# A change to a kernel

A Trainium2 kernel in Tile. Each change is traced through the code before it is run; then its result is given, and at the end why.

## The inputs

From the reference program:

~~~python
D_MODEL = 2048
BATCH = 1
SEQ = 256
DEPTH = 2
N_BRANCH = 4
BRANCH_W = D_MODEL // 4
RET_HEADS = 4
RET_DK = BRANCH_W // (2 * RET_HEADS)
RET_DV = BRANCH_W // RET_HEADS
RET_CHUNK = 128
ROPE_BASE = 10000.0
S5_GROUP = 16
S5_GROUPS = BRANCH_W // S5_GROUP
S5_STATE = 64
GLA_HEADS = 4
GLA_DK = BRANCH_W // (2 * GLA_HEADS)
GLA_DV = BRANCH_W // GLA_HEADS
GLA_RANK = 16
GLA_GATE_TEMP = 16.0
GLA_CHUNK = 16
POOL_WINDOWS = (2, 4, 8, 16)
POOL_GROUP = BRANCH_W // len(POOL_WINDOWS)
POOL_PAD = max(POOL_WINDOWS)
D_FF = 5504
CONV_W = 3
EPS = 1e-6
IN_SIZES = (
    RET_HEADS * RET_DK, RET_HEADS * RET_DK, RET_HEADS * RET_DV, BRANCH_W,
    BRANCH_W,
    GLA_HEADS * GLA_DK, GLA_HEADS * GLA_DK, GLA_HEADS * GLA_DV, BRANCH_W, GLA_RANK,
    BRANCH_W,
    N_BRANCH * D_MODEL,
)
N_IN = sum(IN_SIZES)
kernel_name = 'hybrid_gated_parallel_mixer'
~~~

The reference program's inputs, by name, type and shape:

~~~text
x: float32 [1, 256, 2048]
positions: int32 [1, 256]
norm_mix_g: float32 [2, 2048]
w_in: float32 [2, 2048, 12304]
s5_a_re: float32 [2, 32, 64]
s5_a_im: float32 [2, 32, 64]
s5_log_dt: float32 [2, 32]
s5_b_re: float32 [2, 32, 64, 16]
s5_b_im: float32 [2, 32, 64, 16]
s5_c_re: float32 [2, 32, 16, 64]
s5_c_im: float32 [2, 32, 16, 64]
s5_d: float32 [2, 512]
s5_w_glu: float32 [2, 512, 512]
gla_w_gate: float32 [2, 16, 256]
gla_b_gate: float32 [2, 256]
pool_w: float32 [2, 4, 128, 128]
pool_scale: float32 [2, 512]
w_branch: float32 [2, 4, 512, 2048]
w_out: float32 [2, 2048, 2048]
norm_ffn_g: float32 [2, 2048]
w_up: float32 [2, 2048, 11008]
conv_w: float32 [2, 3, 11008]
conv_b: float32 [2, 11008]
w_down: float32 [2, 5504, 2048]
final_g: float32 [2048]
~~~

## The kernel

This version passes the check below. Parts that the changes do not touch are left out, as marked.

~~~python
import math
from contextlib import ExitStack, contextmanager
from types import SimpleNamespace
import numpy as np
import concourse.bass as bass
from concourse import mybir
from concourse._compat import with_exitstack
F32 = mybir.dt.float32
F32R = mybir.dt.float32r
I32 = mybir.dt.int32
U8 = mybir.dt.uint8
AF = mybir.ActivationFunctionType
ALU = mybir.AluOpType
D = 2048
T = 256
DEPTH = 2
KD = D // 128
FF = 5504
KF = FF // 128
NIN = 12304
EPS = 1e-6
MAGIC = 12582912.0
CHUNK = 1024
C_RQ, C_RV, C_RG, C_SU, C_GQ, C_GV, C_GG, C_GR, C_PU, C_GATE = (
    0, 512, 1024, 1536, 2048, 2560, 3072, 3584, 3600, 4112)
VEC = {}
# ... lines 27 to 32 left out
NVEC = _n
CON = {}
# ... lines 35 to 39 left out
NCON = _n
NMSK = 512 + 7 * 256
NOSYNC = mybir.DependencyInfo(mybir.DependencyClass.NoSync, mybir.DependencyReason.DATA)
POOL_WIN = (2, 4, 8, 16)
C2PI = 6.283185307179586
PI_A = 6.28125
PI_B = float(np.float32(np.round((C2PI - PI_A) * 2.0 ** 21) / 2.0 ** 21))
PI_C = float(np.float32(C2PI - PI_A - PI_B))
# ... lines 48 to 51 left out
WLIM = 0.4999998
def constants():
    c = np.zeros((128, NCON), np.float32)
    def put(name, v):
        o, w = CON[name]
        c[:, o:o + w] = v
# ... lines 58 to 69 left out
    put("inv", np.tile(inv.astype(np.float32), 4)[:, None])
# ... lines 71 to 74 left out
    tt = np.arange(T, dtype=np.float64)[None, :]
    dec = []
# ... lines 77 to 84 left out
    for lv in range(7):
        L = 1 << lv
# ... lines 87 to 90 left out
def colmajor(v):
    v = np.asarray(v)
    n = v.shape[-1] // 128
    return np.ascontiguousarray(np.swapaxes(v.reshape(v.shape[:-1] + (n, 128)), -1, -2))
# ... lines 95 to 103 left out
    vec = np.zeros((DEPTH, 128, NVEC), np.float32)
    def put(name, v):
        o, w = VEC[name]
        vec[:, :, o:o + w] = v
# ... lines 108 to 121 left out
    sB = np.zeros((DEPTH, 128, 2, 4, 128), np.float32)
    sC = np.zeros((DEPTH, 128, 2, 16, 32), np.float32)
# ... lines 124 to 134 left out
def trunk(ctx: ExitStack, tc, d, outT, dbg=None):
    nc = tc.nc
    tc.cur_priority = 1000000
    PS = bass.MemoryType.PSUM
    MM = dict(skip_group_check=True)
    cpool = ctx.enter_context(tc.tile_pool(name="cpool", bufs=1))
    xpool = ctx.enter_context(tc.tile_pool(name="xpool", bufs=1))
    rawp = ctx.enter_context(tc.tile_pool(name="rawp", bufs=3))
    hip = ctx.enter_context(tc.tile_pool(name="hip", bufs=3))
    lop = ctx.enter_context(tc.tile_pool(name="lop", bufs=3))
    sm = ctx.enter_context(tc.tile_pool(name="sm", bufs=2))
    P = SimpleNamespace()
    @contextmanager
    def narrow(l):
        with ExitStack() as pools:
            for name in ("sp", "mp") if l == 0 else ("mp", "sp"):
                p = pools.enter_context(tc.tile_pool(name=f"{name}{l}", bufs=2, space=PS, reuse_waits="tile"))
                if name == "mp":
                    P.main = p
                else:
                    P.small = lambda tag="ps", sp=p: sp.tile([128, 512], F32, tag=tag, name=tag)
            yield
    @contextmanager
    def wide(l):
        with tc.tile_pool(name=f"mw{l}", bufs=4, space=PS, reuse_waits="tile") as P.main:
            P.small = lambda: P.main.tile([128, 2, 512], F32, tag="mp", name="ps")[:, 0, :]
            yield
    @contextmanager
    def later(delta):
        p = tc.cur_priority
        tc.cur_priority = p + delta
        yield
        tc.cur_priority = p
    con = cpool.tile([128, NCON], F32, name="con")
    with later(200):
        nc.scalar.dma_start(con, d["con"])
    msk = cpool.tile([128, NMSK], U8, name="msk")
    def C(name):
        o, w = CON[name]
        return con[:, o:o + w]
    ident, ones = C("ident"), C("ones")
    hpool = ctx.enter_context(tc.tile_pool(name="hpool", bufs=1))
    dpool = ctx.enter_context(tc.tile_pool(name="dpool", bufs=1, space=bass.MemoryType.DRAM))
    h = hpool.tile([128, KD, T], F32, tag="h", name="h")
    hsrc = d["xT"].rearrange("(k p) t -> p k t", p=128)
    def load_h(b):
        nc.sync.dma_start(h[:, 4 * b:4 * b + 4], hsrc[:, 4 * b:4 * b + 4])
    tt = nc.vector.tensor_tensor
    ts = nc.vector.tensor_scalar
    stt = nc.vector.scalar_tensor_tensor
    act = nc.scalar.activation
    ptt = nc.gpsimd.tensor_tensor
    pts = nc.gpsimd.tensor_scalar
    anchor = [None]
    def order(then):
        tc.add_manual_dep(then.ins, anchor[0].ins.name, NOSYNC, reason="order")
        return then
    def prio(offset=4000):
        return tc.high_priority(offset=offset)
    side = []
    def start(gen, wait=0):
        side.append([wait, gen])
    def pump():
        for s in list(side):
            s[0] -= 1
            if s[0] < 0:
                try:
                    s[0] = next(s[1]) - 1
                except StopIteration:
                    side.remove(s)
    def finish():
        while side:
            pump()
    def psmall():
        return P.small()
    def split(hi, lo, src):
        i = nc.scalar.copy(hi, src)
        tt(lo, src, hi.bitcast(F32), op=ALU.subtract)
        return i
    def split_scaled(hi, lo, src, c):
        nc.scalar.mul(hi, src, c)
        stt(lo, src, c, hi.bitcast(F32), op0=ALU.mult, op1=ALU.subtract)
    def vecs(l):
        v = sm.tile([128, NVEC], F32, tag="vec", name="vec")
        (nc.sync if l == 0 else nc.scalar).dma_start(v, d["vec"][l])
        def V(name, i=None, n=1):
            o, w = VEC[name]
            return v[:, o:o + w] if i is None else v[:, o + i:o + i + n]
        return V
    def load(kn, parts):
        w = sum(ap.shape[1] for ap in parts)
        raw = rawp.tile([128, CHUNK // w, w], F32, tag="raw", name="raw")
        n = 0
        for ap in parts:
            nc.sync.dma_start(raw[:, :kn, n:n + ap.shape[1]], ap.rearrange("(k p) n -> p k n", p=128))
            n += ap.shape[1]
        hi = hip.tile([128, CHUNK // w, w], F32R, tag="hi", name="hi")
        lo = lop.tile([128, CHUNK // w, w], F32R, tag="lo", name="lo")
        with prio():
            anchor[0] = split(hi[:, :kn], lo[:, :kn], raw[:, :kn])
        return hi, lo, n
    def mm_ws(kt, rows, X):
        ps = P.main.tile([128, 4, T], F32, tag="mp", name="mp")
        for c in range(0, kt, 2):
            hi, lo, n = load(2, rows(c * 128, (c + 2) * 128))
            for k in range(2):
                kk = c + k
                for j in range(n // 128):
                    sl = slice(j * 128, (j + 1) * 128)
                    for i, (a, b) in enumerate(((hi, 0), (hi, 1), (lo, 0))):
                        nc.tensor.matmul(ps[:, j, :], a[:, k, sl], X[:, kk, b, :],
                                         start=(kk == 0 and i == 0 and j % 2 == 0),
                                         stop=(kk == kt - 1 and i == 2), **MM)
            pump()
        return ps
    def mm_wide(kt, rows, X, step=2):
        pss = []
        for c in range(0, kt, step):
            kn = min(step, kt - c)
            hi, lo, n = load(kn, rows(c * 128, (c + kn) * 128))
            if c == 0:
                pss = [P.main.tile([128, 2, 2, T], F32, tag="mp", name="mp") for _ in range(n // 256)]
            for k in range(kn):
                kk = c + k
                for j in range(n // 128):
                    sl = slice(j * 128, (j + 1) * 128)
                    ps = pss[j // 2][:, j % 2]
                    nc.tensor.matmul(ps.rearrange("p a t -> p (a t)"), hi[:, k, sl],
                                     X[:, kk].rearrange("p a t -> p (a t)"),
                                     start=(kk == 0), stop=(kk == kt - 1), **MM)
                    nc.tensor.matmul(ps[:, 0], lo[:, k, sl], X[:, kk, 0, :],
                                     start=False, stop=(kk == kt - 1), **MM)
            pump()
        return pss
    def mm_xs(kt, rows, X):
        ps = P.main.tile([128, 2, 512], F32, tag="mp", name="mp")
        for c in range(0, kt, 2):
            hi, lo, n = load(2, rows(c * 128, (c + 2) * 128))
            for k in range(2):
                kk = c + k
                for j in range(2):
                    sl = slice(j * 128, (j + 1) * 128)
                    for i, (a, b) in enumerate(((0, hi), (0, lo), (1, hi))):
                        nc.tensor.matmul(ps[:, j, :], X[:, kk, a, sl], b[:, k, :],
                                         start=(kk == 0 and i == 0),
                                         stop=(kk == kt - 1 and i == 2), **MM)
            pump()
        return ps
    def norm_start():
        return sm.tile([128, T], F32, tag="ss", name="ss")
    def norm_part(b, h, ss, g, X):
        for k in range(4 * b, 4 * b + 4):
            if X is not None:
                with prio(3930 - 8 * k):
                    split_scaled(X[:, k, 0], X[:, k, 1], h[:, k, :], g[:, k:k + 1])
            with prio(3900 if b == 3 else 3800):
                if k == 0:
                    act(ss, h[:, k, :], AF.Square)
                else:
                    sq = sm.tile([128, T], F32, tag="sq", name="sq")
                    act(sq, h[:, k, :], AF.Square)
                    (tt if b == 3 else ptt)(ss, ss, sq, op=ALU.add)
    def residual(h, b, pss):
        with prio():
            for i, ps in enumerate(pss):
                m = slice(4 * b + 2 * i, 4 * b + 2 * i + 2)
                for a in range(2):
                    tt(h[:, m], h[:, m], ps[:, :, a], op=ALU.add)
    def norm_end(ss, R):
        ps = psmall()
        for t in range(2):
            nc.tensor.matmul(ps[:, t:t + 1], ss[:, t * 128:(t + 1) * 128], ones[:, 0:1],
                             start=True, stop=True, **MM)
        with prio():
            ms = sm.tile([128, 2], F32, tag="ms", name="ms")
            ts(ms, ps[:, 0:2], 1.0 / D, EPS, op0=ALU.mult, op1=ALU.add)
            R.r = sm.tile([128, 2], F32, tag="rc", name="rc")
            ptt(R.r, ms, C("mhalf")[:, 0:2], op=ALU.pow)
            dg = sm.tile([128, 2, 128], F32, tag="dg", name="dg", bufs=1)
            for t in range(2):
                ts(dg[:, t], ident, R.r[:, t:t + 1], None, op0=ALU.mult)
        yield 1
        ps2 = psmall()
        for t in range(2):
            nc.tensor.matmul(ps2[:, t * 128:(t + 1) * 128], ones, dg[:, t], start=(t == 0),
                             stop=True, **MM)
        with prio():
            R.rb = sm.tile([128, T], F32, tag="rb", name="rb")
            nc.scalar.copy(R.rb, ps2[:, :T])
    cosr = cpool.tile([128, T], F32, name="cosr")
    sinr = cpool.tile([128, T], F32, name="sinr")
    def rotary_tables(pool):
        pi = pool.tile([128, T], I32, tag="s_v", name="posi")
        nc.scalar.dma_start(pi, d["pos"])
        ang = pool.tile([128, T], F32, tag="s_k", name="ang")
        order(nc.vector.tensor_copy(ang, pi))
        ts(ang, ang, C("inv"), None, op0=ALU.mult)
        k = pool.tile([128, T], F32, tag="s_v", name="kk")
        ts(k, ang, INV2PI, MAGIC, op0=ALU.mult, op1=ALU.add)
        ts(k, k, MAGIC, None, op0=ALU.subtract)
        for c in (PI_A, PI_B, PI_C):
            stt(ang, k, -c, ang, op0=ALU.mult, op1=ALU.add)
        ts(ang, ang, -3.1415925, 3.1415925, op0=ALU.max, op1=ALU.min)
        act(sinr, ang, AF.Sin)
        act(cosr, ang, AF.Sin, scale=0.5)
        act(cosr, cosr, AF.Square)
        ts(cosr, cosr, -2.0, 1.0, op0=ALU.mult, op1=ALU.add)
    def bc(ap, n):
        return ap.unsqueeze(1).to_broadcast([128, n, T])
    def branch_tiles(pool):
        return pool.tile([128, 4, 2, T], F32R, tag="br", name="br", bufs=3)
    def head_out(pool, ops, sg, r, br):
        st = pool.tile([128, 8, 6], F32, tag="hst", name="hst", bufs=1)
        mv = pool.tile([128, 8, 2], F32, tag="hmv", name="hmv", bufs=1)
        for t in range(2):
            for i in range(4):
                nc.vector.bn_stats(st[:, 4 * t + i, :], ops[t][:, i * 128:(i + 1) * 128])
        for i in range(8):
            nc.vector.bn_aggr(mv[:, i, :], st[:, i, :])
        ve = pool.tile([128, 8], F32, tag="hve", name="hve", bufs=1)
        ts(ve, mv[:, :, 1], EPS, None, op0=ALU.add)
        rs = pool.tile([128, 8], F32, tag="hrs", name="hrs", bufs=1)
        ptt(rs, ve, C("mhalf")[:, 0:8], op=ALU.pow)
        y = pool.tile([128, 2, 512], F32, tag="k4", name="hy", bufs=6)
        for t in range(2):
            ts(rs[:, 4 * t:4 * t + 4], rs[:, 4 * t:4 * t + 4], r[:, t:t + 1], 0.5,
               op0=ALU.mult, op1=ALU.mult)
            for i in range(4):
                ts(y[:, t, i * 128:(i + 1) * 128], ops[t][:, i * 128:(i + 1) * 128],
                   mv[:, 4 * t + i, 0:1], rs[:, 4 * t + i:4 * t + i + 1],
                   op0=ALU.subtract, op1=ALU.mult)
        tt(y, y, sg, op=ALU.mult)
        yield 8
        for i in range(4):
            if i % 2 == 0:
                ps = psmall()
            for t in range(2):
                o = (i % 2) * T + t * 128
                nc.tensor.transpose(ps[:, o:o + 128], y[:, t, i * 128:(i + 1) * 128], ident)
            if i % 2 == 1:
                s = ps[:, :].rearrange("p (a t) -> p a t", a=2)
                split(br[:, i - 1:i + 1, 0], br[:, i - 1:i + 1, 1], s)
                yield 1
    def silu_gate(pool, ps, r):
        sg = pool.tile([128, 2, 512], F32, tag="k4", name="sg", bufs=6)
        rh = sm.tile([128, 2], F32, tag="rh", name="rh")
        ts(rh, r, 0.5, None, op0=ALU.mult)
        with prio():
            for t in range(2):
                act(sg[:, t], ps[:, t], AF.Tanh, scale=rh[:, t:t + 1])
                stt(sg[:, t], sg[:, t], 1.0, ps[:, t], op0=ALU.add, op1=ALU.mult)
        return sg
    def retention(pool, qk, rv, sg, r, br):
        rot = pool.tile([128, 4, T], F32, tag="k4", name="rot", bufs=6)
# ... lines 389 to 393 left out
            p3 = ps[:, :].rearrange("p (a t) -> p a t", a=2)
            tt(rot[:, 2 * a:2 * a + 2], p3, bc(sinr, 2), op=ALU.mult)
        tt(qk, qk, bc(cosr, 4), op=ALU.mult)
        ptt(rot, rot, qk, op=ALU.add)
        yield 4
        dec = pool.tile([128, 4, T], F32, tag="k4", name="dec", bufs=6)
        nc.scalar.dma_start(dec, d["decay"].rearrange("p (h t) -> p h t", h=4))
        P1 = pool.tile([128, 4, T], F32, tag="k4", name="P1", bufs=6)
        P2 = pool.tile([128, 4, 128], F32, tag="k2", name="P2", bufs=4)
        for a in range(2):
            pss = [psmall(), psmall()]
            for o, sc, t0 in ((0, slice(0, 128), 0), (T, slice(128, T), 128)):
                for j, ps in enumerate(pss):
                    b = slice(64 * j, 64 * j + 64)
                    nc.tensor.matmul(ps[:, o:o + T - t0], rot[b, 2 + a, sc], rot[b, a, t0:T],
                                     start=(o == 0), stop=True, **MM)
            for j, ps in enumerate(pss):
                tt(P1[:, 2 * a + j], ps[:, 0:T], dec[:, 2 * a + j, :], op=ALU.mult)
                tt(P2[:, 2 * a + j], ps[:, T:384], dec[:, 2 * a + j, 0:128], op=ALU.mult)
            yield 2
        ops = [psmall(), psmall()]
        for hd in range(4):
            e = slice(hd * 128, (hd + 1) * 128)
            nc.tensor.matmul(ops[0][:, e], P1[:, hd, 0:128], rv[:, 0, e], start=True, stop=True, **MM)
            nc.tensor.matmul(ops[1][:, e], P1[:, hd, 128:T], rv[:, 0, e], start=True, stop=False, **MM)
            nc.tensor.matmul(ops[1][:, e], P2[:, hd], rv[:, 1, e], start=False, stop=True, **MM)
        yield from head_out(pool, ops, sg, r, br)
    def gla(pool, l, V, qk, grT, gv, sg, r, br):
        wg = pool.tile([32, 256], F32, tag="k1", name="wg", bufs=1)
        for i in range(2):
            nc.scalar.dma_start(wg[16 * i:16 * i + 16], d["gla_w_gate"][l])
        ps = psmall()
        for a in range(2):
            nc.tensor.matmul(ps[:, a * T:(a + 1) * T], wg[:, a * 128:(a + 1) * 128], grT,
                             start=(a == 0), stop=True, **MM)
        Pm = pool.tile([128, 2 * T], F32, tag="k2", name="gP", bufs=4)
        Sm = pool.tile([128, 2 * T], F32, tag="k2", name="gS", bufs=4)
        for a in range(2):
            s = slice(a * T, (a + 1) * T)
            ts(Pm[:, s], ps[:, s], V("gb", a), 0.0, op0=ALU.add, op1=ALU.min)
            act(Sm[:, s], ps[:, s], AF.Abs, bias=V("gb", a))
        act(Sm, Sm, AF.Exp, scale=-1.0)
        act(Sm, Sm, AF.Ln, bias=1.0)
        tt(Pm, Pm, Sm, op=ALU.subtract)
        yield 4
        nc.gpsimd.memset(Sm, 0.0)
        A = pool.tile([128, 2, 512], F32, tag="k4", name="gA", bufs=6)
        nc.gpsimd.memset(A, 0.0)
        A2 = pool.tile([128, 2, T], F32, tag="k2", name="gA2", bufs=4)
        F = pool.tile([128, 2 * T], F32, tag="k2", name="gF", bufs=4)
        mo = 0
        pss = [psmall(), psmall()]
        for i in range(4):
            a, t = i // 2, slice((i % 2) * 128, (i % 2) * 128 + 128)
            for j, ps in enumerate(pss):
                b = slice(64 * j, 64 * j + 64)
                nc.tensor.matmul(ps[:, i * 128:(i + 1) * 128], qk[b, 2 + a, t], qk[b, a, t],
                                 start=True, stop=True, **MM)
        for j, ps in enumerate(pss):
            nc.vector.copy_predicated(A[:, j, :], msk[:, 0:512], ps[:, :])
        mo = 512
        q2 = qk[:, 0:2, :].rearrange("p a t -> p (a t)")
        k2 = qk[:, 2:4, :].rearrange("p a t -> p (a t)")
        for lv in range(8):
            L = 1 << lv
            def half(x, i):
                return x.rearrange("p (b c) -> p b c", c=2 * L)[:, :, i * L:(i + 1) * L]
            act(half(F, 0), half(Sm, 0), AF.Exp, scale=1.0 / 16)
            act(half(F, 1), half(Pm, 1), AF.Exp, scale=1.0 / 16)
            X = pool.tile([128, 2, T], F32, tag="k2", name="gX", bufs=4)
# ... lines 464 to 467 left out
            if lv < 7:
                nb = 2 * T // (2 * L)
                def blk(x):
                    return x.rearrange("p (b c) -> p b c", c=L)
                pss = [psmall(), psmall()]
# ... lines 473 to 477 left out
                for j, ps in enumerate(pss):
                    nc.vector.copy_predicated(half(A[:, j, :], 1), blk(msk[:, mo:mo + 256]), half(ps, 1))
                mo += 256
                def total(x, i):
                    return x.rearrange("p (b c) -> p b c", c=2 * L)[
                        :, :, (i + 1) * L - 1:(i + 1) * L].to_broadcast([128, nb, L])
                tt(half(Sm, 0), half(Sm, 0), total(Pm, 1), op=ALU.add)
                tt(half(Pm, 1), half(Pm, 1), total(Pm, 0), op=ALU.add)
            else:
                pss = [psmall(), psmall()]
                for a in range(2):
                    for j, ps in enumerate(pss):
                        b = slice(64 * j, 64 * j + 64)
                        nc.tensor.matmul(ps[:, a * 128:(a + 1) * 128], X[b, a, 0:128],
                                         X[b, a, 128:T], start=True, stop=True, **MM)
                for j, ps in enumerate(pss):
                    nc.vector.tensor_copy(A2[:, j, :], ps[:, 0:T])
        yield 2
        ops = [psmall(), psmall()]
        for hd in range(4):
            j, a = hd % 2, hd // 2
            e = slice(hd * 128, (hd + 1) * 128)
            a0 = 2 * a * 128
            nc.tensor.matmul(ops[0][:, e], A[:, j, a0:a0 + 128], gv[:, 0, e], start=True, stop=True, **MM)
            nc.tensor.matmul(ops[1][:, e], A2[:, j, a * 128:(a + 1) * 128], gv[:, 0, e],
                             start=True, stop=False, **MM)
            nc.tensor.matmul(ops[1][:, e], A[:, j, a0 + 128:a0 + 256], gv[:, 1, e],
                             start=False, stop=True, **MM)
        yield from head_out(pool, ops, sg, r, br)
    def pooling(pool, l, V, ps, rb, br):
        pw = pool.tile([128, 4, 128], F32, tag="k2", name="pw", bufs=4)
        nc.scalar.dma_start(pw, d["pool_w"][l])
        A = pool.tile([128, 4, 16 + T], F32, tag="k4", name="poA", bufs=6)
        B = pool.tile([128, 4, 16 + T], F32, tag="k4", name="poB", bufs=6)
        p = pool.tile([128, 4, T], F32, tag="k4", name="pop", bufs=6)
        with prio():
            tt(p, ps, bc(rb, 4), op=ALU.mult)
        nc.gpsimd.memset(A[:, :, 0:16], 0.0)
        nc.gpsimd.memset(B[:, :, 0:16], 0.0)
        W = 16 + T
        nc.gpsimd.tensor_copy(A[:, :, 16:], p)
        src, dst = A, B
        for g in range(4):
            s = 1 << g
            ptt(dst[:, g:, s:], src[:, g:, s:], src[:, g:, :W - s], op=ALU.add)
            tab = C("ptab")[:, 16 * g:16 * g + 16]
            ptt(dst[:, g, 16:32], dst[:, g, 16:32], tab, op=ALU.mult)
            nc.gpsimd.tensor_scalar(dst[:, g, 32:], dst[:, g, 32:], 1.0 / POOL_WIN[g], None, op0=ALU.mult)
            ptt(p[:, g, :], dst[:, g, 16:], p[:, g, :], op=ALU.subtract)
            src, dst = dst, src
        yield 24
        for a in range(2):
            po = psmall()
            o = [po[:, i * T:(i + 1) * T] for i in range(2)]
            for i in range(2):
                g = 2 * a + i
                nc.tensor.matmul(o[i], pw[:, g, :], p[:, g, :], start=(i == 0), stop=True, **MM)
            for i in range(2):
                g = 2 * a + i
                split_scaled(br[:, g, 0], br[:, g, 1], o[i], V("pscale", g))
    def s5_params(pool, l, V):
        sC = pool.tile([128, 2, 16, 32], F32, tag="s5t", name="sC", bufs=1)
        nc.scalar.dma_start(sC, d["sC"][l])
        sB = pool.tile([128, 2, 4, 128], F32, tag="sB", name="sB", bufs=1)
        nc.scalar.dma_start(sB, d["sB"][l])
        qs = pool.tile([128, 64, 16], F32, tag="qs", name="qs", bufs=1)
        cnt = [0]
        def t16():
            cnt[0] += 1
            return qs[:, cnt[0] - 1, :]
        def o2(a, b, op, out=None):
            out = t16() if out is None else out
            ptt(out, a, b, op=op)
            return out
        def o1(a, s1, op0, s2=None, op1=None, out=None):
            out = t16() if out is None else out
            if s2 is None:
                pts(out, a, s1, None, op0=op0)
            else:
                pts(out, a, s1, s2, op0=op0, op1=op1)
            return out
        M, S, AD = ALU.mult, ALU.subtract, ALU.add
        are, aim = V("are"), V("aim")
        dt = t16()
        order(ptt(dt, C("e"), V("ldt"), op=ALU.pow))
        mag = o2(C("e"), o2(are, dt, M), ALU.pow)
        th = o2(aim, dt, M)
# ... lines 565 to 582 left out
        order(act(sn, w, AF.Sin, scale=C2PI))
        cs = t16()
        order(act(cs, w, AF.Sin, scale=C2PI / 2))
# ... lines 586 to 593 left out
        cf = pool.tile([128, 2, 16, 32], F32, tag="cf", name="cf", bufs=1)
# ... lines 595 to 604 left out
    def s5(pool, outer, l, V, su, R):
        sB, cf, mag, fh, fl = (yield from s5_params(pool, l, V))
        io = C("iota")
        M, S, AD = ALU.mult, ALU.subtract, ALU.add
        y = outer.tile([128, 4, T], F32, tag="sy", name="sy", bufs=1)
        def tmp(tag, bufs=1):
            return pool.tile([128, T], F32, tag=tag, name=tag, bufs=bufs)
# ... lines 612 to 645 left out
        def outputs(q, xs):
            py = P.small("pbu")
            for ri in range(2):
                for i, x in enumerate(xs):
                    b = 32 * i
                    nc.tensor.matmul(py[b:b + 32, 0:T], cf[:, ri, 4 * q + i, :], x[ri], start=(ri == 0),
                                     stop=(ri == 1), tile_position=(0, b), **MM)
            stt(y[:, q, :], su[:, q, :], V("sd", q), py[:, 0:T], op0=M, op1=AD)
        xs = []
        for i in range(0, 16, 2):
            pss = [P.small("pbu"), P.small("pbu")]
            for ri in range(2):
                for j, ps in enumerate(pss):
                    q, b = (i + j) // 4, 32 * ((i + j) % 4)
                    nc.tensor.matmul(ps[:, ri * T:(ri + 1) * T], sB[b:b + 32, ri, q, :], su[b:b + 32, q, :],
                                     start=(ri == 0), stop=True, tile_position=(b, 0), **MM)
            xs += [states(i + j, ps) for j, ps in enumerate(pss)]
            yield 5
            if i % 4 == 0 and i > 0:
                outputs(i // 4 - 1, xs[i - 4:i])
            yield 5
        yield 4
        outputs(3, xs[12:16])
        g = pool.tile([128, 4, T], F32, tag="s5t", name="sg5", bufs=1)
        act(g, y, AF.Square)
        ts(g, g, 0.044715, 1.0, op0=M, op1=AD)
        tt(g, g, y, op=M)
        act(g, g, AF.Tanh, scale=math.sqrt(2.0 / math.pi))
        stt(y, g, 1.0, y, op0=AD, op1=M)
        R.yb = branch_tiles(outer)
        split(R.yb[:, :, 0], R.yb[:, :, 1], y)
        R.y = y
    def wcols(w, c0, n):
        return lambda r0, r1: [w[r0:r1, c0:c0 + n]]
    def new_x():
        return xpool.tile([128, KD, 2, T], F32R, tag="x", name="X")
    warm = sm.tile([128, 1], F32, tag="warm", name="warm", bufs=1)
    nc.vector.memset(warm, 0.0)
    act(warm, warm, AF.Tanh)
    ctx.enter_context(tc.manual_schedule(engines={mybir.EngineType.PE}))
    V = vecs(0)
    load_h(0)
    for b in range(1, 4):
        with later(110 + 20 * b):
            load_h(b)
    X = new_x()
    ss = norm_start()
    for b in range(4):
        norm_part(b, h, ss, V("gmix"), X)
    R = SimpleNamespace()
    start(norm_end(ss, R), 6)
    hsave = hsrc
    def mixer(l, V, X, R, outer, pool):
        win = d["w_in"][l]
        def proj(c):
            return mm_ws(KD, wcols(win, c, 512), X)
        def projx(c):
            return mm_xs(KD, wcols(win, c, 512), X)
        def gate(n, blk):
            ps = proj(C_GATE + n * D + blk * 512)
            th = outer.tile([128, 4, T], F32, tag="th", name="th", bufs=1)
            with prio():
                tt(th, ps, bc(R.rb, 4), op=ALU.mult)
                act(th, th, AF.Tanh, scale=0.5)
            return th
        def up(n, blk, br, th, m, first=False):
            ps = mm_ws(4, wcols(d["w_branch"][l, n], blk * 512, 512), br)
            with prio():
                if first:
                    stt(m, th, 1.0, ps, op0=ALU.add, op1=ALU.mult)
                else:
                    stt(th, th, 1.0, ps, op0=ALU.add, op1=ALU.mult)
                    ptt(m, m, th, op=ALU.add)
        ps = proj(C_PU)
        r, rb = R.r, R.rb
# ... lines 721 to 723 left out
        ps = proj(C_SU)
        su = outer.tile([128, 4, T], F32, tag="su", name="su")
        with prio():
            tt(su, ps, bc(rb, 4), op=ALU.mult)
        start(s5(pool, outer, l, V, su, R))
        if l == 0:
            rotary_tables(pool)
            mf = pool.tile([128, 576], F32, tag="k4", name="mf", bufs=6)
            nc.scalar.dma_start(mf, d["msk"])
            for lv in range(8):
                w = 128 if lv == 0 else 64
                o = 0 if lv == 0 else 64 * (lv + 1)
                nc.gpsimd.tensor_copy(msk[:, 4 * o:4 * (o + w)].rearrange("p (a c) -> p a c", a=4),
                                      mf[:, o:o + w].unsqueeze(1).to_broadcast([128, 4, w]))
        ps = proj(C_RQ)
        rqk = pool.tile([128, 4, T], F32, tag="k4", name="rqk", bufs=6)
        with prio():
            tt(rqk, ps, bc(rb, 4), op=ALU.mult)
        ps = projx(C_RV)
        rv = pool.tile([128, 2, 512], F32, tag="k4", name="rv", bufs=6)
        for t in range(2):
            with prio():
                nc.scalar.mul(rv[:, t], ps[:, t], r[:, t:t + 1])
        ps = projx(C_RG)
        sg = silu_gate(pool, ps, r)
        br_ret = branch_tiles(outer)
        start(retention(pool, rqk, rv, sg, r, br_ret))
        ps = proj(C_GQ)
        gqk = pool.tile([128, 4, T], F32, tag="k4", name="gqk", bufs=6)
        with prio():
            stt(gqk[:, 0:2], ps[:, 0:2], 0.125, bc(rb, 2), op0=ALU.mult, op1=ALU.mult)
            tt(gqk[:, 2:4], ps[:, 2:4], bc(rb, 2), op=ALU.mult)
        wgr = pool.tile([128, KD, 16], F32, tag="k1", name="wgr", bufs=1)
        nc.scalar.dma_start(wgr, d["w_gr"][l])
        gr2 = pool.tile([128, KD, 2, 16], F32R, tag="k2", name="gr2", bufs=4)
        split(gr2[:, :, 0], gr2[:, :, 1], wgr)
        ps = projx(C_GV)
        gv = pool.tile([128, 2, 512], F32, tag="k4", name="gv", bufs=6)
        with prio():
            for t in range(2):
                nc.scalar.mul(gv[:, t], ps[:, t], r[:, t:t + 1])
        ps = psmall()
        for k in range(KD):
            nc.tensor.matmul(ps[0:32, 0:T], gr2[:, k].rearrange("p a n -> p (a n)"), X[:, k, 0],
                             start=(k == 0), stop=False, **MM)
            nc.tensor.matmul(ps[0:16, 0:T], gr2[:, k, 0], X[:, k, 1], start=False, stop=(k == KD - 1), **MM)
        grT = pool.tile([32, T], F32, tag="grT", name="grT", bufs=1)
        with prio():
            tt(grT, ps[0:32, 0:T], rb[0:32, :], op=ALU.mult)
        ps = projx(C_GG)
# ... lines 774 to 776 left out
        mg = hpool.tile([128, KD, T], F32, tag="h", name="mg")
        for n, br in ((3, br_pool), (0, br_ret), (2, br_gla)):
            for blk in range(4):
                th = gate(n, blk)
                up(n, blk, br, th, mg[:, 4 * blk:4 * blk + 4, :], first=(n == 3))
        ps = mm_ws(4, wcols(d["s5_w_glu"][l], 0, 512), R.yb)
        y5 = R.y
        br_s5 = branch_tiles(outer)
        zt = pool.tile([128, 4, T], F32, tag="s5t", name="zt", bufs=1)
        act(zt, ps, AF.Tanh, scale=0.25)
        stt(y5, zt, 1.0, y5, op0=ALU.add, op1=ALU.mult)
        split_scaled(br_s5[:, :, 0], br_s5[:, :, 1], y5, 0.25)
        ths = [gate(1, 0)]
        return mg, gate, up, br_s5, ths
    for l in range(DEPTH):
        last = l + 1 == DEPTH
        with tc.tile_pool(name=f"mix{l}", bufs=1, reuse_waits="tile") as outer, ExitStack() as mixb:
            with narrow(l):
                with tc.tile_pool(name=f"mixa{l}", bufs=1, reuse_waits="tile") as pool:
                    mg, gate, up, br_s5, ths = mixer(l, V, X, R, outer, pool)
                pool = mixb.enter_context(tc.tile_pool(name=f"mixb{l}", bufs=1, reuse_waits="tile"))
                M = pool.tile([128, KD, 2, T], F32R, tag="m", name="M")
                for blk in range(4):
                    m = slice(4 * blk, 4 * blk + 4)
                    up(1, blk, br_s5, ths.pop(0), mg[:, m])
                    if blk < 3:
                        ths.append(gate(1, blk + 1))
                    with prio():
                        split_scaled(M[:, m, 0], M[:, m, 1], mg[:, m], 0.5)
            h = hpool.tile([128, KD, T], F32, tag="h", name="h")
            ss = norm_start()
            X = new_x()
            for blk in range(4):
                m = slice(4 * blk, 4 * blk + 4)
                nc.scalar.dma_start(h[:, m], hsave[:, m])
            widectx = wide(l)
            widectx.__enter__()
            for blk in range(4):
                residual(h, blk, mm_wide(KD, wcols(d["w_out"][l], blk * 512, 512), M))
                norm_part(blk, h, ss, V("gffn"), X)
            R = SimpleNamespace()
            start(norm_end(ss, R), 6)
        with tc.tile_pool(name=f"ffn{l}", bufs=1, reuse_waits="tile") as pool:
            G = pool.tile([128, KF, 2, T], F32R, tag="g", name="G")
            wup = d["w_up"][l]
            for b0 in range(0, KF, 2):
                nt = min(2, KF - b0)
                c0 = b0 * 128
                def rows(r0, r1):
                    return [wup[r0:r1, c0:c0 + nt * 128], wup[r0:r1, FF + c0:FF + c0 + nt * 128]]
                pss = mm_wide(KD, rows, X, 4 // nt)
                with prio():
                    u = pool.tile([128, 4, T], F32, tag="u", name="u")
                    uc = pool.tile([128, 4, T], F32, tag="uc", name="uc")
                    n = 2 * nt
                    for i, ps in enumerate(pss):
                        m = slice(2 * i, 2 * i + 2)
                        nc.scalar.copy(u[:, m], ps[:, :, 1])
                        tt(u[:, m], u[:, m], ps[:, :, 0], op=ALU.add)
                    tt(u[:, :n], u[:, :n], bc(R.rb, n), op=ALU.mult)
                    for j in range(n):
                        ci = b0 + j if j < nt else KF + b0 + j - nt
                        act(uc[:, j], u[:, j], AF.Identity, bias=V("cb", ci), scale=V("cw2", ci))
                        stt(uc[:, j, 1:], u[:, j, :T - 1], V("cw1", ci), uc[:, j, 1:], op0=ALU.mult, op1=ALU.add)
                        stt(uc[:, j, 2:], u[:, j, :T - 2], V("cw0", ci), uc[:, j, 2:], op0=ALU.mult, op1=ALU.add)
                    act(uc[:, :nt], uc[:, :nt], AF.Silu)
                    tt(uc[:, :nt], uc[:, :nt], uc[:, nt:n], op=ALU.mult)
                    split(G[:, b0:b0 + nt, 0], G[:, b0:b0 + nt, 1], uc[:, :nt])
            Vn = None if last else vecs(l + 1)
            ss = norm_start()
            X = None if last else new_x()
            if last:
                hg = xpool.tile([128, KD, T], F32, tag="x", name="hg")
            else:
                hsave = dpool.tile([128, KD, T], F32, tag="hs", name="hs")
            for blk in range(4):
                m = slice(4 * blk, 4 * blk + 4)
                residual(h, blk, mm_wide(KF, wcols(d["w_down"][l], blk * 512, 512), G))
                norm_part(blk, h, ss, None if last else Vn("gmix"), X)
                for k in range(4 * blk, 4 * blk + 4 if last else 0):
                    nc.scalar.mul(hg[:, k], h[:, k], V("gfin", k))
                if not last:
                    nc.scalar.dma_start(hsave[:, m], h[:, m])
            R = SimpleNamespace()
            start(norm_end(ss, R), 0 if last else 6)
            if last:
                finish()
        widectx.__exit__(None, None, None)
        V = Vn
    osrc = outT.rearrange("(k p) t -> p k t", p=128)
    for k in range(0, KD, 4):
        e = k + (2 if k < 12 else 4)
        tt(hg[:, k:e], hg[:, k:e], bc(R.rb, e - k), op=ALU.mult)
        if e < k + 4:
            ptt(hg[:, e:k + 4], hg[:, e:k + 4], bc(R.rb, k + 4 - e), op=ALU.mult)
        nc.sync.dma_start(osrc[:, k:k + 4], hg[:, k:k + 4])
def kernel(**inputs):
    import concourse.bacc as bacc
# ... lines 875 to 878 left out
    d = {n: nc.dram_tensor(n, a.shape, mybir.dt.from_np(a.dtype), kind="ExternalInput").ap()
         for n, a in arrays.items()}
    out = nc.dram_tensor("outT", (D, T), F32, kind="ExternalOutput").ap()
    with tile.TileContext(nc) as tc:
        trunk(tc, d, out)
    res = run_bass_kernel_spmd(nc, [arrays], core_ids=[0])
# ... lines 885 to 887 left out
~~~

## The check

Each version is built for the chip and then run in the instruction-level simulator with its race detector on. The run must end, and the outputs must be finite and agree with the reference within bounds. A version can fail by a data race, a semaphore race, a deadlock, NaN or inf, wrong values, a read of memory that it has not written, or a refusal by the build. The simulator fills memory that was never written with NaN and refuses most reads of bytes that still belong to an earlier tile. Tile gives a tile its slot at its first write; tiles of one tag take their slots in the order in which the code first writes them, while other ready work may be reordered; a deadlock over slots is found when the kernel is built. The race detector takes semaphore waits and drains, with what follows from them, as order. Queue order serves between TensorE's matmuls and transposes, except in the row-tile case below; on another engine it does not order a compute instruction's write after an earlier compute instruction's read, whatever the distance. It also counts as data races, when nothing orders them, two engines on one PSUM bank and 32-partition quadrant, reads included; two matmuls from different row tiles of one tiling mode into one bank and quadrant; and two Pool instructions in which different Q7 cores both read or both write the same 16 partitions, the cores being counted from each operand's start partition. A wait on an engine's compute instruction covers its earlier compute instructions. Most reads of SBUF or PSUM bytes last written under another tensor's name are refused, padding included.

## Change 1, to the kernel above

~~~diff
--- before.py
+++ after.py
@@ -166,8 +166,9 @@
         yield
         tc.cur_priority = p
     con = cpool.tile([128, NCON], F32, name="con")
-    with later(200):
-        nc.scalar.dma_start(con, d["con"])
+    def load_con():
+        order(nc.scalar.dma_start(con, d["con"]))
+        yield 0
     msk = cpool.tile([128, NMSK], U8, name="msk")
     def C(name):
         o, w = CON[name]
@@ -177,8 +178,8 @@
     dpool = ctx.enter_context(tc.tile_pool(name="dpool", bufs=1, space=bass.MemoryType.DRAM))
     h = hpool.tile([128, KD, T], F32, tag="h", name="h")
     hsrc = d["xT"].rearrange("(k p) t -> p k t", p=128)
-    def load_h(b):
-        nc.sync.dma_start(h[:, 4 * b:4 * b + 4], hsrc[:, 4 * b:4 * b + 4])
+    def load_h(a, b):
+        nc.sync.dma_start(h[:, a:b], hsrc[:, a:b])
     tt = nc.vector.tensor_tensor
     ts = nc.vector.tensor_scalar
     stt = nc.vector.scalar_tensor_tensor
@@ -216,7 +217,12 @@
         stt(lo, src, c, hi.bitcast(F32), op0=ALU.mult, op1=ALU.subtract)
     def vecs(l):
         v = sm.tile([128, NVEC], F32, tag="vec", name="vec")
-        (nc.sync if l == 0 else nc.scalar).dma_start(v, d["vec"][l])
+        if l == 0:
+            nc.sync.dma_start(v[:, 0:KD], d["vec"][l, :, 0:KD])
+            with later(150):
+                nc.sync.dma_start(v[:, KD:], d["vec"][l, :, KD:])
+        else:
+            order(nc.scalar.dma_start(v, d["vec"][l]))
         def V(name, i=None, n=1):
             o, w = VEC[name]
             return v[:, o:o + w] if i is None else v[:, o + i:o + i + n]
@@ -226,12 +232,22 @@
         raw = rawp.tile([128, CHUNK // w, w], F32, tag="raw", name="raw")
         n = 0
         for ap in parts:
-            nc.sync.dma_start(raw[:, :kn, n:n + ap.shape[1]], ap.rearrange("(k p) n -> p k n", p=128))
+            src = ap.rearrange("(k p) n -> p k n", p=128)
+            dst = raw[:, :kn, n:n + ap.shape[1]]
+            if anchor[0] is None:
+                for k in range(kn):
+                    nc.sync.dma_start(dst[:, k], src[:, k])
+            else:
+                nc.sync.dma_start(dst, src)
             n += ap.shape[1]
         hi = hip.tile([128, CHUNK // w, w], F32R, tag="hi", name="hi")
         lo = lop.tile([128, CHUNK // w, w], F32R, tag="lo", name="lo")
         with prio():
-            anchor[0] = split(hi[:, :kn], lo[:, :kn], raw[:, :kn])
+            if anchor[0] is None:
+                for k in range(kn):
+                    anchor[0] = split(hi[:, k], lo[:, k], raw[:, k])
+            else:
+                anchor[0] = split(hi[:, :kn], lo[:, :kn], raw[:, :kn])
         return hi, lo, n
     def mm_ws(kt, rows, X):
         ps = P.main.tile([128, 4, T], F32, tag="mp", name="mp")
@@ -253,7 +269,7 @@
             kn = min(step, kt - c)
             hi, lo, n = load(kn, rows(c * 128, (c + kn) * 128))
             if c == 0:
-                pss = [P.main.tile([128, 2, 2, T], F32, tag="mp", name="mp") for _ in range(n // 256)]
+                pss = [P.main.tile([128, 2, 2, T], F32, tag="mp", name="mp") for _ in range((n + 255) // 256)]
             for k in range(kn):
                 kk = c + k
                 for j in range(n // 128):
@@ -282,24 +298,25 @@
         return ps
     def norm_start():
         return sm.tile([128, T], F32, tag="ss", name="ss")
-    def norm_part(b, h, ss, g, X):
-        for k in range(4 * b, 4 * b + 4):
+    def norm_part(ks, h, ss, g, X):
+        for k in ks:
             if X is not None:
                 with prio(3930 - 8 * k):
                     split_scaled(X[:, k, 0], X[:, k, 1], h[:, k, :], g[:, k:k + 1])
-            with prio(3900 if b == 3 else 3800):
+            with prio(3900 if k >= 12 else 3800):
                 if k == 0:
                     act(ss, h[:, k, :], AF.Square)
                 else:
                     sq = sm.tile([128, T], F32, tag="sq", name="sq")
                     act(sq, h[:, k, :], AF.Square)
-                    (tt if b == 3 else ptt)(ss, ss, sq, op=ALU.add)
-    def residual(h, b, pss):
-        with prio():
-            for i, ps in enumerate(pss):
-                m = slice(4 * b + 2 * i, 4 * b + 2 * i + 2)
+                    (tt if k >= 12 else ptt)(ss, ss, sq, op=ALU.add)
+    def residual(h, k, pss):
+        with prio():
+            for ps in pss:
+                n = min(2, KD - k)
                 for a in range(2):
-                    tt(h[:, m], h[:, m], ps[:, :, a], op=ALU.add)
+                    tt(h[:, k:k + n], h[:, k:k + n], ps[:, :n, a], op=ALU.add)
+                k += n
     def norm_end(ss, R):
         ps = psmall()
         for t in range(2):
@@ -325,7 +342,7 @@
     sinr = cpool.tile([128, T], F32, name="sinr")
     def rotary_tables(pool):
         pi = pool.tile([128, T], I32, tag="s_v", name="posi")
-        nc.scalar.dma_start(pi, d["pos"])
+        order(nc.scalar.dma_start(pi, d["pos"]))
         ang = pool.tile([128, T], F32, tag="s_k", name="ang")
         order(nc.vector.tensor_copy(ang, pi))
         ts(ang, ang, C("inv"), None, op0=ALU.mult)
@@ -397,7 +414,7 @@
         ptt(rot, rot, qk, op=ALU.add)
         yield 4
         dec = pool.tile([128, 4, T], F32, tag="k4", name="dec", bufs=6)
-        nc.scalar.dma_start(dec, d["decay"].rearrange("p (h t) -> p h t", h=4))
+        order(nc.scalar.dma_start(dec, d["decay"].rearrange("p (h t) -> p h t", h=4)))
         P1 = pool.tile([128, 4, T], F32, tag="k4", name="P1", bufs=6)
         P2 = pool.tile([128, 4, 128], F32, tag="k2", name="P2", bufs=4)
         for a in range(2):
@@ -421,7 +438,7 @@
     def gla(pool, l, V, qk, grT, gv, sg, r, br):
         wg = pool.tile([32, 256], F32, tag="k1", name="wg", bufs=1)
         for i in range(2):
-            nc.scalar.dma_start(wg[16 * i:16 * i + 16], d["gla_w_gate"][l])
+            order(nc.scalar.dma_start(wg[16 * i:16 * i + 16], d["gla_w_gate"][l]))
         ps = psmall()
         for a in range(2):
             nc.tensor.matmul(ps[:, a * T:(a + 1) * T], wg[:, a * 128:(a + 1) * 128], grT,
@@ -506,7 +523,7 @@
         yield from head_out(pool, ops, sg, r, br)
     def pooling(pool, l, V, ps, rb, br):
         pw = pool.tile([128, 4, 128], F32, tag="k2", name="pw", bufs=4)
-        nc.scalar.dma_start(pw, d["pool_w"][l])
+        order(nc.scalar.dma_start(pw, d["pool_w"][l]))
         A = pool.tile([128, 4, 16 + T], F32, tag="k4", name="poA", bufs=6)
         B = pool.tile([128, 4, 16 + T], F32, tag="k4", name="poB", bufs=6)
         p = pool.tile([128, 4, T], F32, tag="k4", name="pop", bufs=6)
@@ -537,9 +554,9 @@
                 split_scaled(br[:, g, 0], br[:, g, 1], o[i], V("pscale", g))
     def s5_params(pool, l, V):
         sC = pool.tile([128, 2, 16, 32], F32, tag="s5t", name="sC", bufs=1)
-        nc.scalar.dma_start(sC, d["sC"][l])
+        order(nc.scalar.dma_start(sC, d["sC"][l]))
         sB = pool.tile([128, 2, 4, 128], F32, tag="sB", name="sB", bufs=1)
-        nc.scalar.dma_start(sB, d["sB"][l])
+        order(nc.scalar.dma_start(sB, d["sB"][l]))
         qs = pool.tile([128, 64, 16], F32, tag="qs", name="qs", bufs=1)
         cnt = [0]
         def t16():
@@ -684,14 +701,14 @@
     act(warm, warm, AF.Tanh)
     ctx.enter_context(tc.manual_schedule(engines={mybir.EngineType.PE}))
     V = vecs(0)
-    load_h(0)
-    for b in range(1, 4):
-        with later(110 + 20 * b):
-            load_h(b)
+    load_h(0, 2)
+    for b, p in ((2, 107), (4, 130), (8, 160), (12, 190)):
+        with later(p):
+            load_h(b, 4 * (b // 4) + 4)
+    start(load_con())
     X = new_x()
     ss = norm_start()
-    for b in range(4):
-        norm_part(b, h, ss, V("gmix"), X)
+    norm_part(range(KD), h, ss, V("gmix"), X)
     R = SimpleNamespace()
     start(norm_end(ss, R), 6)
     hsave = hsrc
@@ -729,7 +746,7 @@
         if l == 0:
             rotary_tables(pool)
             mf = pool.tile([128, 576], F32, tag="k4", name="mf", bufs=6)
-            nc.scalar.dma_start(mf, d["msk"])
+            order(nc.scalar.dma_start(mf, d["msk"]))
             for lv in range(8):
                 w = 128 if lv == 0 else 64
                 o = 0 if lv == 0 else 64 * (lv + 1)
@@ -754,7 +771,7 @@
             stt(gqk[:, 0:2], ps[:, 0:2], 0.125, bc(rb, 2), op0=ALU.mult, op1=ALU.mult)
             tt(gqk[:, 2:4], ps[:, 2:4], bc(rb, 2), op=ALU.mult)
         wgr = pool.tile([128, KD, 16], F32, tag="k1", name="wgr", bufs=1)
-        nc.scalar.dma_start(wgr, d["w_gr"][l])
+        order(nc.scalar.dma_start(wgr, d["w_gr"][l]))
         gr2 = pool.tile([128, KD, 2, 16], F32R, tag="k2", name="gr2", bufs=4)
         split(gr2[:, :, 0], gr2[:, :, 1], wgr)
         ps = projx(C_GV)
@@ -811,9 +828,9 @@
                 nc.scalar.dma_start(h[:, m], hsave[:, m])
             widectx = wide(l)
             widectx.__enter__()
-            for blk in range(4):
-                residual(h, blk, mm_wide(KD, wcols(d["w_out"][l], blk * 512, 512), M))
-                norm_part(blk, h, ss, V("gffn"), X)
+            for k in range(0, KD, 4):
+                residual(h, k, mm_wide(KD, wcols(d["w_out"][l], k * 128, 512), M))
+                norm_part(range(k, k + 4), h, ss, V("gffn"), X)
             R = SimpleNamespace()
             start(norm_end(ss, R), 6)
         with tc.tile_pool(name=f"ffn{l}", bufs=1, reuse_waits="tile") as pool:
@@ -849,13 +866,14 @@
                 hg = xpool.tile([128, KD, T], F32, tag="x", name="hg")
             else:
                 hsave = dpool.tile([128, KD, T], F32, tag="hs", name="hs")
-            for blk in range(4):
-                m = slice(4 * blk, 4 * blk + 4)
-                residual(h, blk, mm_wide(KF, wcols(d["w_down"][l], blk * 512, 512), G))
-                norm_part(blk, h, ss, None if last else Vn("gmix"), X)
-                for k in range(4 * blk, 4 * blk + 4 if last else 0):
-                    nc.scalar.mul(hg[:, k], h[:, k], V("gfin", k))
-                if not last:
+            for k, n in ((0, 4), (4, 4), (8, 4), (12, 3), (15, 1)) if last else ((0, 4), (4, 4), (8, 4), (12, 4)):
+                m = slice(k, k + n)
+                residual(h, k, mm_wide(KF, wcols(d["w_down"][l], k * 128, n * 128), G, 8 // n))
+                norm_part(range(k, k + n), h, ss, None if last else Vn("gmix"), X)
+                if last:
+                    for i in range(k, k + n):
+                        nc.scalar.mul(hg[:, i], h[:, i], V("gfin", i))
+                else:
                     nc.scalar.dma_start(hsave[:, m], h[:, m])
             R = SimpleNamespace()
             start(norm_end(ss, R), 0 if last else 6)
~~~

### Trace

1. The hunks, in the diff's order:
- `con`: its DMA moves into the generator `load_con`, behind `order`.
- `load_h(a, b)`: slices of `h` in place of block numbers.
- `vecs`: for layer 0, two DMAs split at column KD=16; otherwise one DMA behind `order`.
- `load`: the first call is split per k; `raw`, `hi` and `lo` keep their tags.
- `mm_wide`: the PSUM tile count becomes `(n + 255) // 256`, tag `mp`, 2 banks each.
- `norm_part(ks, ...)` and `residual(h, k, pss)`: take tile indices; the latter uses `n = min(2, KD - k)`.
- `order` around ACT DMAs for `pos`, `decay`, `wg`, `pw`, `sC`, `sB`, `mf`, `wgr`.
- Prologue: `h` is loaded as 0-2, 2-4, 4-8, 8-12, 12-16, and `start(load_con())` is added.
- `w_out` loop: steps k by 4.
- `w_down` loop: the last layer uses (0,4), (4,4), (8,4), (12,3), (15,1) with step `8 // n`.

2. Is `anchor[0]` still None when `load_con` calls `order`? The entry starts with wait 0. The first `pump` comes at the end of the first trip of `proj(C_PU)`, after `load(2, ...)` has run `anchor[0] = split(...)`, and `split` returns the ACT copy. The first pump takes the wait to -1 and runs the DMA. After `yield 0` the wait is -1, the next pump takes it to -2, and the generator ends and is removed. The anchor exists.

3. Does anything read `con` before that DMA is traced? `norm_end` starts with wait 6, so its body with `ones` runs on the seventh pump. `norm_part` takes `V("gmix")`, not `C`. `C("ident")` only builds a slice. The write precedes the reads in program order, and Tile adds the waits.

4. Can the ordered DMAs form a cycle? Each edge points from a DMA back to a copy traced earlier, and the copy depends on `raw`, `hi` and `lo` slots whose users are earlier too. For `wgr` the anchor is from the `projx` or `proj` before it. `vecs(1)` runs after many loads. All edges run with program order, so program order satisfies them.

5. First `load`: w=512, raw is [128,2,512], kn=2. DMAs write `dst[:, 0]` and `dst[:, 1]`, n reaches 512. In the split loop, the None test is made once, before the loop, so both k=0 and k=1 are split and `anchor[0]` ends at the second copy. Both rows of `hi` and `lo` are filled before the matmuls.

6. `h` and `vec` coverage: for b=2, `4 * (2 // 4) + 4` is 4; b=4 gives 8; b=8 gives 12; b=12 gives 16. With 0-2 the range 0-16 is whole. For `vec`, columns 0:16 and 16:NVEC meet exactly, whatever the omitted offsets in `VEC` are, and a reader across the split waits for both.

7. `norm_part`: `range(KD)` gives k=0 `act(ss, ...)`, then GpSimd adds for 1-11 and VectorE adds for 12-15, the same choice as block 3. The operands are SBUF, legal for GpSimd. In the last layer, `range(12, 15)` then `range(15, 16)` cover the same indices.

8. `load` under the new widths: n=3 gives w=384, `CHUNK // w` = 2, step `8 // 3` = 2, so kn=2 fits; the final trip c=42 has kn=1. n=1 gives w=128, 8 rows, step 8; c=0 has kn=8, c=40 has kn=min(8,3)=3. Only rows below kn are split and multiplied. 1024 elements stays the largest slot.

9. Tile counts in `mm_wide`: n=512 gives 767//256=2, n=256 gives 511//256=1, n=384 gives 639//256=2, n=128 gives 383//256=1. Old callers are unchanged. For n=384, `range(n // 128)` is j=0,1,2: j=0 writes `pss[0][:, 0]`, j=1 `pss[0][:, 1]`, j=2 `pss[1][:, 0]`. `pss[1][:, 1]`, the second 2 KiB bank of that tile, gets no matmul. For n=128 only `pss[0][:, 0]` is written.

10. Does `residual` stay inside the written halves? First by trips on `w_out`: k=0, pss of 2: n=min(2,16)=2, then k=2, n=2. At k=12: n=min(2,4)=2, then k=14, n=min(2,2)=2. All four halves were written there, since n=512.
Last layer, (15,1): k=15, n=min(2,1)=1, so only `ps[:, :1, a]` is read: written.
Last layer, (12,3): first tile, k=12, n=2, halves 0 and 1 written. Second tile, k=14: `n = min(2, KD - k)` = min(2, 16-14) = 2. The limit is KD, not the block's end at 15. The read is `ps[:, :2, a]` for a=0 and a=1, so it takes `pss[1][:, 1, 0]` and `pss[1][:, 1, 1]`, and adds them into `h[:, 15]`.

11. Is anything else writing that half? The tile is new from `P.main.tile([128, 2, 2, T], ...)`, and its only writers are the `mm_wide` matmuls of step 9. The Trainium skill says `first_mm` clears bits in the bank containing the output, not data, and only that bank, so bank 1 keeps its old bytes. `wide` has 4 slots of 2 banks, filling all 8 banks; the layer's earlier `w_down` and `w_up` calls write both banks of their tiles, so this bank holds bytes from an earlier tile. VectorE's `tt` reads it in the last layer on every schedule.

12. Would the value be harmless later? (15,1) adds the proper product for tile 15 to `h[:, 15]`, but the stale term stays and goes into `ss` and `hg[:, 15]`. That consequence would follow the read itself, which comes earlier.

13. Weighing: `load_con`, the first-load split, the ordered DMAs and the new widths all close. The certain fault is the second-tile read in `residual` for (12,3), met in layer 1's `w_down`. The check refuses a read of bytes still belonging to an earlier tile, ahead of any value comparison, so the forecast is that refusal; wrong values would be the next form.

Verdict before the run: it reads memory that it has not written, or goes out of bounds (chance of passing: 3 in 100).

### Result

The version read memory that it had not written, or went out of bounds.

~~~text
RuntimeError: Attempt to read data for psum tensor mp_29870 (id: 320) accessed memory that's potentially conflicting with
  - mp_28874 (line 272, id: 316)
~~~

## Trying a fix

Steps 9, 10 and 11 found this fault. `mp_29870` (id 320) is the tile whose unwritten half `residual` reads; `mp_28874` (id 316), made at line 272 in `mm_wide`, still owns those bytes. The repair must give `residual` its block's end, because a tile's shape does not show which halves matmuls filled.

~~~diff
--- before.py
+++ after.py
@@ -311,8 +311,8 @@
                     act(sq, h[:, k, :], AF.Square)
                     (tt if k >= 12 else ptt)(ss, ss, sq, op=ALU.add)
-    def residual(h, k, pss):
+    def residual(h, k, e, pss):
         with prio():
             for ps in pss:
-                n = min(2, KD - k)
+                n = min(2, e - k)
                 for a in range(2):
                     tt(h[:, k:k + n], h[:, k:k + n], ps[:, :n, a], op=ALU.add)
@@ -830,5 +830,5 @@
             widectx.__enter__()
             for k in range(0, KD, 4):
-                residual(h, k, mm_wide(KD, wcols(d["w_out"][l], k * 128, 512), M))
+                residual(h, k, k + 4, mm_wide(KD, wcols(d["w_out"][l], k * 128, 512), M))
                 norm_part(range(k, k + 4), h, ss, V("gffn"), X)
             R = SimpleNamespace()
@@ -869,5 +869,5 @@
             for k, n in ((0, 4), (4, 4), (8, 4), (12, 3), (15, 1)) if last else ((0, 4), (4, 4), (8, 4), (12, 4)):
                 m = slice(k, k + n)
-                residual(h, k, mm_wide(KF, wcols(d["w_down"][l], k * 128, n * 128), G, 8 // n))
+                residual(h, k, k + n, mm_wide(KF, wcols(d["w_down"][l], k * 128, n * 128), G, 8 // n))
                 norm_part(range(k, k + n), h, ss, None if last else Vn("gmix"), X)
                 if last:
~~~

For (12,3) the second tile now gets min(2, 15 - 14) = 1, so only its written half is read; (15,1) gets 1, and every four-wide block still gets 2 and 2. No tile, slot or matmul changes, so space is as before. The remaining risk is a second fault hidden behind this read, in the prologue's new order or the narrow blocks' loads, where the trace's steps 2 to 8 found none. Chance of passing: 90 in 100.

The patched version passed the check.

The pass confirms that the width read in `residual` was the fault and that the rest of the change holds in this check; the patched version was not run on a chip. The patch cures the fault and gives up no part of the change and no overlap. "The repair must give `residual` its block's end" is too strong: `mm_wide` could instead return a last tile cut to its written half, with `residual` taking the width from that.

## Why change 1 failed

The case is decided by the check's refusal of a read of bytes that still belong to an earlier tile. Before the change every `w_down` and `w_out` block was 512 columns wide, so the matmuls wrote both halves of both tiles and the fixed width of two was always covered.

A chip would be harmed (not run): the Trainium skill's PSUM page says a `first_mm` matmul clears bits, not data, and only in the bank of its output, so stale sums would be added into `h[:, 15]`, which feeds `ss` and `hg`.

The trace in hindsight. The forecast before the first run was right, and step 10 decided it, against the written halves counted in step 9; the recount agrees. Step 11 rightly expected the bytes of an earlier `mp` tile. The doubts about `load_con`, the ordered DMAs and the split first load in steps 2 to 5 are settled in the simulator, since the patched version leaves those lines as they are. Step 6 touched left-out `VEC` offsets only where it said that they do not matter.

To carry over. When equal column blocks are replaced by unequal ones, compare the width each consumer reads from a PSUM tile with the columns the matmuls wrote for that block; a clamp on the total size leaves an inner short block open.
